# A change to a kernel

A Trainium2 kernel in raw Bass. Each change is traced through the code before it is run; then its result is given, and at the end why.

## The inputs

From the reference program:

~~~python
D_MODEL = 1024
BATCH = 1
SEQ = 1024
DEPTH = 1
DEC_BATCH = 1
DEC_SEQ = 256
PAST_LEN = 128
GRID_W = 64
CHUNK = 128
A_GROUPS = 4
A_WIDTH = 512
A_GC = A_WIDTH // A_GROUPS
POOL_WINDOWS = (2, 4, 8, 16)
B_WIDTH = 512
B_GC = B_WIDTH // len(POOL_WINDOWS)
N_HEADS = 8
N_KV_HEADS = 2
HEAD_DIM = 64
C_WIDTH = N_HEADS * HEAD_DIM
KV_WIDTH = N_KV_HEADS * HEAD_DIM
Q_BLOCK = 128
ROPE_THETA = 10000.0
ROPE_PAIRS_AXIS = HEAD_DIM // 4
D_WIDTH = 512
CONV_W = 3
N_BRANCHES = 4
A_COLS = 2 * A_WIDTH
B_COLS = B_WIDTH
C_COLS = C_WIDTH + 2 * KV_WIDTH
D_COLS = 3 * D_WIDTH
G_COLS = N_BRANCHES * D_MODEL
OFF_A = 0
OFF_B = OFF_A + A_COLS
OFF_C = OFF_B + B_COLS
OFF_D = OFF_C + C_COLS
OFF_G = OFF_D + D_COLS
N_IN = OFF_G + G_COLS
N_EXPERTS = 16
D_FF_EXPERT = 1024
EC_CAPACITY = 2
ALPHA = (2 * DEPTH) ** 0.25
BETA = (8 * DEPTH) ** -0.25
LN_EPS = 1e-5
RMS_EPS = 1e-6
kernel_name = 'hybrid_bidir_encoder_two_groups'
_drawn_inputs = setup_inputs
def setup_inputs(seed: int = 0) -> dict:
    key = jax.random.key(seed)
    ks = iter(jax.random.split(key, 40))
    def nrm(shape, scale):
        return jax.random.normal(next(ks), shape, jnp.float32) * scale
    L, D, E, F = DEPTH, D_MODEL, N_EXPERTS, D_FF_EXPERT
    return {
        'x_prompt': nrm((BATCH, SEQ, D), 1.0),
        'x_sample': nrm((DEC_BATCH, DEC_SEQ, D), 1.0),
        'c_prompt': nrm((BATCH, D), 1.0),
        'c_sample': nrm((DEC_BATCH, D), 1.0),
        'w_ada': nrm((L, D, 6 * D), 0.5 * D ** -0.5),
        'b_ada': nrm((L, 6 * D), 0.02),
        'w_in': nrm((L, D, N_IN), D ** -0.5),
        'a_ln_g': 1.0 + nrm((L, A_WIDTH), 0.02),
        'a_ln_b': nrm((L, A_WIDTH), 0.02),
        'a_ws': nrm((L, A_GROUPS, CHUNK, CHUNK), CHUNK ** -0.5),
        'a_bs': 1.0 + nrm((L, A_GROUPS, CHUNK), 0.02),
        'b_wg': nrm((L, len(POOL_WINDOWS), B_GC, B_GC), B_GC ** -0.5),
        'b_scale': 1.0 + nrm((L, B_WIDTH), 0.02),
        'c_q_g': 1.0 + nrm((L, HEAD_DIM), 0.02),
        'c_k_g': 1.0 + nrm((L, HEAD_DIM), 0.02),
        'd_conv': nrm((L, CONV_W, D_WIDTH), CONV_W ** -0.5),
        'p_a': nrm((L, A_WIDTH, D), A_WIDTH ** -0.5),
        'p_b': nrm((L, B_WIDTH, D), B_WIDTH ** -0.5),
        'p_c': nrm((L, C_WIDTH, D), C_WIDTH ** -0.5),
        'p_d': nrm((L, D_WIDTH, D), D_WIDTH ** -0.5),
        'w_o': nrm((L, D, D), BETA * D ** -0.5),
        'ln1_g': 1.0 + nrm((L, D), 0.02),
        'ln1_b': nrm((L, D), 0.02),
        'r_w': nrm((L, D, E), D ** -0.5),
        'r_b': nrm((L, E), 0.01),
        'e_w1': nrm((L, E, D, F), D ** -0.5),
        'e_w3': nrm((L, E, D, F), D ** -0.5),
        'e_w2': nrm((L, E, F, D), BETA * F ** -0.5),
        'ln2_g': 1.0 + nrm((L, D), 0.02),
        'ln2_b': nrm((L, D), 0.02),
    }
def setup_inputs(seed=0):
    import zlib
    import numpy as np
    out = dict(_drawn_inputs(seed))
    spreads = {}
    factors = {'b_ada': 4.297,
     'a_ln_g': 64.0,
     'a_ln_b': 64.0,
     'a_bs': 60.763,
     'b_scale': 50.0,
     'c_q_g': 48.327,
     'c_k_g': 48.604,
     'ln1_g': 7.636,
     'ln1_b': 7.703,
     'r_b': 64.0,
     'ln2_g': 7.608,
     'ln2_b': 8.024,
     'r_w': 4.212,
     'e_w1': 4.263,
     'e_w3': 3.973,
     'e_w2': 3.961}
    for name, (base, spread) in spreads.items():
        noise = np.random.default_rng([zlib.crc32(name.encode()), seed]).standard_normal(out[name].shape)
        drawn = base * np.exp(spread * noise) if base else spread * noise
        out[name] = __import__('jax').numpy.asarray(drawn.astype(out[name].dtype))
    for name, factor in factors.items():
        out[name] = (out[name] * factor).astype(out[name].dtype)
    return out
~~~

## The kernel

This version passes the check below. Parts that the changes do not touch are left out, as marked.

~~~python
import itertools
from contextlib import ExitStack
import numpy as np
import concourse.bass as bass
from concourse import mybir
F32 = mybir.dt.float32
U32 = mybir.dt.uint32
ALU = mybir.AluOpType
ACT = mybir.ActivationFunctionType
AX = mybir.AxisListType
ds = bass.ds
P = 128
T_PROMPT, T_SAMPLE = 1024, 256
T = T_PROMPT + T_SAMPLE
TILES = T // P
PAIRS = TILES // 2
PROMPT_PAIRS = T_PROMPT // P // 2
D = 1024
KD = D // P
# ... lines 20 to 29 left out
NE = 16
CAP_P, CAP_S = 2 * T_PROMPT // NE, 2 * T_SAMPLE // NE
CAP = CAP_P + CAP_S
# ... lines 33 to 40 left out
class Chain:
# ... lines 42 to 49 left out
        self.before, self.per = self.n, per_turn
        self.base, self.n = self.before + i * per_turn, 0
    def leave(self, turns):
        assert self.n == self.per, self.n
        self.base, self.n = 0, self.before + turns * self.per
def build(nc, x, c, w_ada, b_ada, w_in, a_ln_g, a_ln_b, a_ws, a_bs, b_wg, b_scale, c_q_g, c_k_g,
          d_conv, p_all, w_o, ln1_g, ln1_b, r_w, r_b, e_w1, e_w3, e_w2, ln2_g, ln2_b,
          rope, inv_count, out):
    with ExitStack() as ctx:
# ... lines 59 to 66 left out
        y_rows = nc.dram_tensor("y_rows", (T, D), F32, kind="Internal").ap()
        ident = sb("ident", [P, P])
# ... lines 69 to 77 left out
        small = sb("small", [P, 64])
# ... lines 79 to 83 left out
        RQ = sb("RQ", [P, 8960])
        RV = sb("RV", [P, 5120])
# ... lines 86 to 88 left out
        RC = sb("RC", [P, 2048])
        hT = R1[:, 0:10240].rearrange("p (k t) -> p k t", k=KD)
        merged = R1[:, 10240:20480].rearrange("p (k t) -> p k t", k=KD)
# ... lines 92 to 118 left out
        PS = ctx.enter_context(nc.psum_tensor("PS", [P, 8, 512], F32))
# ... lines 120 to 173 left out
        m_tile = [row(RC, s).rearrange("p (k n) -> p k n", k=KD) for s in range(2)]
# ... lines 175 to 178 left out
        PT, ST = T_PROMPT // P, T_SAMPLE // P
# ... lines 180 to 197 left out
        idx_p, idx_s = sb("idx_p", [P, NE], U32), sb("idx_s", [CAP_S, NE], U32)
        gate_p, gate_s = sb("gate_p", [P, NE]), sb("gate_s", [P, NE])
        get_idx_p, get_idx_s = sb("get_idx_p", [P, 1], U32), sb("get_idx_s", [CAP_S, 1], U32)
        add_idx_p, add_idx_s = sb("add_idx_p", [P, 1], U32), sb("add_idx_s", [P, 1], U32)
        QW = D // 4
        idx_q, quarter = sb("idx_q", [P, NE], U32), sb("quarter", [P, 1])
        top_ps = PS[:, 7, 0:2 * TK].rearrange("p (a n) -> p a n", a=2)
        flip_ps = PS[:, 6, 0:2 * NE].rearrange("p (a n) -> p a n", a=2)
        w_half = [RV[:, 0:4096].rearrange("p (k n) -> p k n", k=KD)]
        w_half += [R1[:, 4096 * c:4096 * c + 4096].rearrange("p (k n) -> p k n", k=KD) for c in (4, 3, 2, 1, 0)]
        xg_p, xg_s = RQ[:, 0:D], RQ[0:CAP_S, D:2 * D]
        xgT, gT = (RQ[:, 2048 + 1280 * i:3328 + 1280 * i].rearrange("p (k n) -> p k n", k=KD) for i in range(2))
        g2_p, g2_s = RQ[:, 4608:4608 + D], RQ[:, 5632:5632 + QW]
        out_p, out_s = RQ[:, 5888:6912], RQ[:, 6912:6912 + QW]
        silu = [RQ[:, 7168 + CAP * s:7168 + CAP * (s + 1)] for s in range(2)]
        xt_p = PS[:, 0:2, :].rearrange("p a (b n) -> p (a b) n", n=P)
        xt_s = PS[:, 2, 0:KD * CAP_S].rearrange("p (k n) -> p k n", k=KD)
        ab_ps = [PS[:, 3 + s, 0:2 * CAP].rearrange("p (a n) -> p a n", a=2) for s in range(2)]
        op_ps = [PS[:, 5 + h, :] for h in range(2)]
        os_ps = PS[:, 7, 0:QW]
        abs_ps = PS[:, 3, :].rearrange("p (m n) -> p m n", m=2)
        silu_s = RQ[:, 7488:7488 + QW]
        gs_ps = PS[:, 4, 0:QW].rearrange("p (c q n) -> p c q n", c=2, q=4)
        ln2g_b, ln2b_b = row(RY, 0), row(RY, 1)
        y_in = [row(RT, 1 + i) for i in range(5)] + [row(RW, i) for i in range(3)] + [row(RC, i) for i in range(ST)]
# ... lines 223 to 228 stand in the diff
        sample_rows_in, router_w_in = sems("sample_rows_in router_w_in")
        y_row_stored, h2_row_stored = [sem("y_row_stored0"), sem("y_row_stored1")], [sem("h2_row_stored0"), sem("h2_row_stored1")]
        merged_tile_taken, w_o_product_done, y_gated, x_added = sems("merged_tile_taken w_o_product_done y_gated x_added")
        var2_ready, rstd2_ready, x1_ready, h2_ready = sems("var2_ready rstd2_ready x1_ready h2_ready")
        h2_turned, h2T_copied, logits_done, logit_max_ready = sems("h2_turned h2T_copied logits_done logit_max_ready")
# ... lines 234 to 237 left out
        sample_ab_done, sample_silu_done, sample_g_ready = sems("sample_ab_done sample_silu_done sample_g_ready")
        sample_g_turned, sample_gT_ready = sems("sample_g_turned sample_gT_ready")
# ... lines 240 to 242 left out
        rows_gathered, xg_p_turned, xgT_p_copied, xgT_s_copied = sems("rows_gathered xg_p_turned xgT_p_copied xgT_s_copied")
        ab_done, silu_done, gT_ready, w2_product_done = sems("ab_done silu_done gT_ready w2_product_done")
        out_p_ready, out_s_ready, last_rows_in = sems("out_p_ready out_s_ready last_rows_in")
        out_p_added, out_s_added = sems("out_p_added out_s_added")
# ... lines 247 to 251 left out
        y_summed, y_mean_ready, y_squared, var3_ready = sems("y_summed y_mean_ready y_squared var3_ready")
        rstd3_ready, y_centred, last_ready = sems("rstd3_ready y_centred last_ready")
# ... lines 254 to 336 left out
        vector_own, pool_own = sems("vector_own pool_own")
        block = ctx.enter_context(nc.Block())
        def ln_cols(which, s):
            return small[:, 16 * which + 8 * s:16 * which + 8 * s + 8]
# ... lines 341 to 368 left out
        def _(sp):
# ... lines 370 to 451 left out
            def rows_turn(i, more):
                for s in range(2):
                    t = 2 * i + s
                    at = sp.snap(256 * i + P * s) if not isinstance(i, int) else 256 * i + P * s
                    if more:
                        sp.wait_ge(x_added, t + 1)
                        sp.dma_start(x_row[s], x[ds(at + 256, P), :]).then_inc(x_tile_in[s], 16)
                    sp.wait_ge(x1_scaled, t + 1)
                    sp.dma_start(y_rows[ds(at, P), :], xa_row[s]).then_inc(y_row_stored[s], 16)
                    sp.wait_ge(h2_ready, t + 1)
                    sp.dma_start(h2_rows[ds(at, P), :], h2_row[s]).then_inc(h2_row_stored[s], 16)
# ... lines 463 to 523 left out
        def _(pool):
            own = Chain(pool, pool_own)
            columns = itertools.cycle(range(16))
            def carrier():
                at = next(columns)
# ... lines 529 to 613 left out
            def power2(var_sem, rstd_sem, cols, count):
                pool.wait_ge(var_sem, count)
                pool.tensor_tensor(cols[:, 7:8], cols[:, 7:8], half[:, 0:1], ALU.pow).then_inc(rstd_sem, 1)
            def take(i, s):
                carrier()
                pool.tensor_copy(m_tile[s], merged[:, :, ds(256 * i + P * s, P)]).then_inc(merged_tile_taken, 1)
# ... lines 620 to 627 left out
                               base=1 - P, pattern=[[1, P]], channel_multiplier=1).then_inc(ident_ready, 1)
            def rows_turn(i, more):
                for s in range(2):
# ... lines 631 to 643 stand in the diff
                for dst, src in pairs:
                    own.did(pool.tensor_copy(dst, src[:, ds(e, 1)]))
                own.settle()
                carrier()
            def gather_first(dst, rows, idx, kept, wait, count):
                indexed(0, ((idx[:, :], kept),), wait, count)
                pool.indirect_dma_start(out=dst, out_offset=None, in_=rows,
                                        in_offset=bass.IndirectOffsetOnAxis(ap=idx[:, 0:1], axis=0)).then_inc(rows_gathered, 16)
            def gather(e, wait, count):
                indexed(e, ((get_idx_p[:, :], idx_p), (get_idx_s[:, :], idx_s)), wait, count)
# ... lines 654 to 663 stand in the diff
                    indexed(e, ((idx[:, :], kept),), ready, e + 1)
                    pool.indirect_dma_start(out=dst, out_offset=bass.IndirectOffsetOnAxis(ap=idx[:, 0:1], axis=0),
                                            in_=src, in_offset=None, compute_op=ALU.add).then_inc(added, 16)
            for s in range(2):
                pool.wait_ge(h2_row_stored[s], 16 * PROMPT_PAIRS)
                pool.wait_ge(y_row_stored[s], 16 * PROMPT_PAIRS)
            pool.wait_ge(top_turned, 1)
            gather_first(xg_p, h2_rows[0:T_PROMPT, :], get_idx_p, idx_p, choice_ready, 2)
            rows_turn(PAIRS - 1, False)
            for s in range(2):
                pool.wait_ge(h2_row_stored[s], 16 * PAIRS)
                pool.wait_ge(y_row_stored[s], 16 * PAIRS)
            gather_first(xg_s, h2_rows, get_idx_s, idx_s, sample_choice_ready, 3)
            gather(1, xg_s_turned, 1)
            scatter(0, True)
            n = own.n
            gather(2, xg_s_turned, 2)
            scatter(1)
            per = own.n - n
            with pool.Fori(2, NE - 1) as e:
                own.enter(e - 2, per)
                gather(e + 1, xg_s_turned, e + 1)
# ... lines 686 to 709 stand in the diff
            act.activation(rows_in[0:16, :], rows_in[0:16, :], ACT.Silu).then_inc(silu_c_done, 1)
            def keep_part1(m):
                act.wait_ge(mod_parts_done, m + 1)
                if m >= 2:
                    act.wait_ge(mod_summed, m - 1)
                act.activation(part_sb[m % 2], part_ps[m % 2], ACT.Copy).then_inc(mod_parts_copied, 1)
# ... lines 716 to 728 left out
            def keep_qk(i, s, turned=tp):
                act.wait_ge(qk_turned, 2 * i + s + 1)
                act.activation(qT[:, :, ds(i * 256 + s * P, P)], turned[s][:, 0:4, :], ACT.Copy)
                act.activation(kT[:, :, ds(i * 256 + s * P, P)], turned[s][:, 4:6, :], ACT.Copy).then_inc(qk_copied, 1)
            def exp(st):
# ... lines 734 to 741 left out
            def scale(st):
# ... lines 743 to 745 left out
                act.activation(p, p, ACT.Copy, scale=inverse[:, 2 * v + 1:2 * v + 2]).then_inc(scaled_by_act, 1)
            def turn(i, group):
                first = isinstance(i, int) and i == 0
                for s in range(2):
# ... lines 750 to 753 left out
                    act.activation(z_qkv[s][:, 0:512], z1, ACT.Copy).then_inc(z_copied, 1)
# ... lines 755 to 757 left out
                    act.activation(z_qkv[s][:, 512:768], z2, ACT.Copy).then_inc(z_copied, 1)
# ... lines 759 to 790 left out
            def copy_turned(st):
                for f, (u, b0, nb, bank) in enumerate(st.fills[:st.half]):
# ... lines 793 to 795 left out
                    act.activation(probT[st.n % 2][:, b0:b0 + nb, st.heads[u] // 4, :],
                                   PS[:, bank, 0:nb * P].rearrange("p (b n) -> p b n", n=P), ACT.Copy).then_inc(probT_by_act, 1)
            def keep_part(st):
# ... lines 799 to 804 left out
                else:
                    act.wait_ge(v_normed, TILES)
                act.activation(part2_sb, part2_ps[not st.prompt], ACT.Copy).then_inc(mod_parts_copied, 1)
            act.wait_ge(qk_rotated, TILES)
# ... lines 809 to 816 left out
            def pair(pr):
# ... lines 818 to 824 left out
                elif before.kind == "cx":
                    act.wait_ge(conv_taken, before.first + 1)
                act.activation(c1, src, ACT.Copy)
                act.activation(c2, src, ACT.Copy).then_inc(block_used, 1)
                if not pr.n:
                    act.wait_ge(mod2_rows_turned, 1)
                    act.activation(rows_in[0:64, :], modr_ps, ACT.Copy).then_inc(mod2_rows_copied, 1)
                if not curve:
                    return
                for name, c, f, t in (("P2", c1, 0, 0), ("P4", pr.c4, 1, 0), ("P5", c3, 1, 1), ("P3", c2, 0, 1)):
                    act.wait_ge(block_used, made(pr, name))
                    at = c if pr.gate else quarter_of(y0, pr.first + f, t)
                    act.activation(at, at, curve).then_inc(gate_ready, 1)
                if pr.both:
# ... lines 839 to 842 left out
                    act.activation(d2, src, ACT.Copy).then_inc(block_used, 1)
                if pr.mixed:
                    for q, name in enumerate(MIX):
# ... lines 846 to 848 left out
                        act.activation(quarter_of(y1, q // 2, q % 2), src, ACT.Copy, scale=colT[:, 76 + q // 2:77 + q // 2]).then_inc(block_used, 1)
            for pr in pairs:
                pair(pr)
            def route(part, t):
                s, sample = t % 2, t >= PT
                if part == "x1":
                    act.wait_ge(x1_ready, t + 1)
                    if t >= 2:
                        act.wait_ge(y_row_stored[s], 8 * (t - s))
                    act.activation(xa_row[s], (x1s_row if sample else x1_row)[s], ACT.Copy, scale=ALPHA).then_inc(x1_scaled, 1)
                elif part == "h":
                    act.wait_ge(h2_turned, t + 1)
                    if sample:
                        act.wait_ge(logit_parts_done, t)
                    act.activation(h2sT if sample else h2T[s], h2ts_ps if sample else h2t_ps, ACT.Copy).then_inc(h2T_copied, 1)
                elif part == "part":
                    act.wait_ge(logit_parts_done, t + 1)
                    act.activation(lpart_sb, lparts_ps if sample else lpart_ps, ACT.Copy).then_inc(logit_parts_copied, 1)
                elif part == "aff":
                    act.wait_ge(affinity_turned, t + 1)
                    row, col = t * P // HALF * 32, t * P % HALF
                    act.activation(affT[row:row + NE, col:col + P], affT_ps[row:row + NE, :], ACT.Copy).then_inc(affinity_copied, 1)
                else:
                    act.wait_ge(logit_max_ready, t + 1)
                    act.activation(aff_t[:, s, 1, :], aff_t[:, s, 0, :], ACT.Exp, bias=small[:, 2 * s:2 * s + 1],
                                   accum_out=small[:, 2 * s + 1:2 * s + 2]).then_inc(route_exp_done, 1)
            act.wait_ge(merge_added, MERGED_ADDS - 2)
# ... lines 876 to 890 stand in the diff
            for s in range(ST):
                act.wait_ge(w_o_product_done, PT + s + 1)
                act.activation(x1s_row[s], y_ps[s], ACT.Copy).then_inc(sample_y_kept, 1)
            def silu_of(e, j, n):
                act.wait_ge(ab_done, 8 * e + j + 1)
                if not (isinstance(e, int) and e == 0 and j < 2):
                    act.wait_ge(gT_ready, 8 * e + j - 1)
                act.activation(silu[j % 2][:, 0:n], ab_ps[j % 2][:, 0, 0:n], ACT.Silu).then_inc(silu_done, 1)
            def expert(e, more):
                for j in range(KD):
                    silu_of(e, j, CAP)
                if more:
                    act.wait_ge(xg_p_turned, e + 2)
                    act.activation(xgT[:, :, 0:CAP_P], xt_p, ACT.Copy).then_inc(xgT_p_copied, 1)
            route("x1", PT)
            act.wait_ge(xg_p_turned, 1)
            act.activation(xgT[:, :, 0:CAP_P], xt_p, ACT.Copy).then_inc(xgT_p_copied, 1)
# ... lines 908 to 923 left out
            silu_of(0, 7, CAP_P)
            act.wait_ge(sample_ab_done, 1)
            act.wait_ge(gT_ready, 8)
            act.activation(silu_s, abs_ps[:, 0, :], ACT.Silu).then_inc(sample_silu_done, 1)
            act.wait_ge(xg_p_turned, 2)
            act.activation(xgT[:, :, 0:CAP_P], xt_p, ACT.Copy).then_inc(xgT_p_copied, 1)
            with act.Fori(1, NE - 1) as e:
                expert(e, True)
            def summed(i):
                act.wait_ge(*y_landed[i])
                act.activation(y_in[i], y_in[i], ACT.Copy, accum_out=last_cols(i)[:, 0:1]).then_inc(y_summed, 1)
            def squared(i):
                act.wait_ge(y_mean_ready, i + 1)
                if i >= 2:
                    act.wait_ge(y_squared, i - 1)
# ... lines 939 to 953 stand in the diff
                summed(i)
            for i in range(PT, TILES):
                squared(i)
        @block.vector
        def _(dve):
# ... lines 959 to 986 left out
            dve.tensor_reduce(every32[:, :], ident[:, :].rearrange("p (a n) -> p n a", n=32)[:, 0:NE, :], AX.X, ALU.add).then_inc(mod_ready_to_multiply, 1)
# ... lines 988 to 1008 left out
            def invert(st, u):
                at = 2 * (st.n % 2) + u
                dve.wait_ge(exp_done, 2 * st.n + u + 1)
                dve.reciprocal(inverse[:, at:at + 1], sums[:, at:at + 1]).then_inc(inverse_ready, 1)
# ... lines 1013 to 1140 left out
            def summed(pr, name):
                m, src, _ = pr.block[name]
                y, f = {"u": y0, "b": y1, "bg": y0}.get(pr.kind), pr.first
                dst, c, need = {"P2": (c1 if y is None else quarter_of(y, f, 0), c1, "P1"), "P6": (c2, c2, "P1"), "P7": (c3, c2, "P6"),
                                "P4": (pr.c4 if y is None else quarter_of(y, f + 1, 0), c3, "P7"),
                                "P5": (c3 if y is None else quarter_of(y, f + 1, 1), c3, "P7"),
                                "P3": (c2 if y is None else quarter_of(y, f, 1), c2, "P5")}[name]
                dve.wait_ge(block_done, m + 1)
                dve.wait_ge(block_used, made(pr, need))
                if name == "P4" and pr.kind == "cx":
                    dst = z_conv[:, 1:1 + HT].rearrange("p (a n) -> p a n", a=2)
                elif name == "P4" and pr.branch == 2:
                    dve.wait_ge(block_used, made(pr, "p11"))
                add = dve.tensor_tensor(dst, c, src, ALU.add)
                if name == "P5":
                    own.did(add)
                    add = dve.tensor_tensor(c2, c2, src, ALU.add)
                add.then_inc(block_used, 1)
            def gated(pr, k):
                c, f, t = ((c1, 0, 0), (pr.c4, 1, 0), (c3, 1, 1), (c2, 0, 1))[k]
                at = quarter_of(merged, pr.first + f, t)
# ... lines 1162 to 1375 left out
            def rows_turn(i, grp, first=False):
# ... lines 1377 to 1421 left out
            def sample_norm(s, piece):
                t, x1 = PT + s, x1s_row[s]
# ... lines 1424 to 1443 left out
            def sort_round(rows, cols, r, n):
                at = affT[rows, 0:cols]
# ... lines 1446 to 1468 left out
            dve.tensor_tensor(idx_p[:, :], index_gap, flip_ps[:, 1, :], ALU.add).then_inc(choice_ready, 1)
            def gated_silu(e, j, n):
                dve.wait_ge(silu_done, 8 * e + j + 1)
                dve.tensor_tensor(gT[:, j, 0:n], silu[j % 2][:, 0:n], ab_ps[j % 2][:, 1, 0:n], ALU.mult).then_inc(gT_ready, 1)
            def sample_out(e, done):
                dve.wait_ge(w2_product_done, done)
                if not (isinstance(e, int) and e == 0):
                    dve.wait_ge(out_s_added, 16 * e)
                dve.scalar_tensor_tensor(out=out_s, in0=os_ps, scalar=gate_s[:, ds(e, 1)], in1=g2_s,
                                         op0=ALU.mult, op1=ALU.mult).then_inc(out_s_ready, 1)
            def prompt_out(e, done, between=None):
                for h in range(2):
                    if h and between:
                        between()
                    dve.wait_ge(w2_product_done, done + h)
                    if h == 0 and not (isinstance(e, int) and e == 0):
                        dve.wait_ge(out_p_added, 16 * e)
                    last = dve.scalar_tensor_tensor(out=out_p[:, 512 * h:512 * h + 512], in0=op_ps[h], scalar=gate_p[:, ds(e, 1)],
                                                    in1=g2_p[:, 512 * h:512 * h + 512], op0=ALU.mult, op1=ALU.mult)
                    if h == 0:
                        own.did(last)
                last.then_inc(out_p_ready, 1)
            def xs_copied(e):
                dve.wait_ge(xg_s_turned, e + 1)
                dve.tensor_copy(xgT[:, :, CAP_P:CAP], xt_s).then_inc(xgT_s_copied, 1)
# ... lines 1494 to 1517 left out
            dve.wait_ge(affinity_copied, TILES)
            for r in (0, 8):
                sort_round(slice(64, 96), T_SAMPLE, r, CAP_S)
            gated_silu(0, 6, CAP_P)
# ... lines 1522 to 1528 left out
            gated_silu(0, 7, CAP_P)
            dve.wait_ge(top_turned, 2)
            own.did(dve.tensor_copy(top_ranks[:, :, 64:80], top_ps[:, :, 64:80]))
            own.settle()
            dve.tensor_copy(gate_s[:, :], top_ranks[:, 0, 64:64 + NE]).then_inc(sample_choice_ready, 1)
# ... lines 1534 to 1545 stand in the diff
            dve.wait_ge(last_gains_in, 32)
            with dve.Fori(1, NE - 1) as e:
                own.enter(e - 1, 1)
                expert(e, True)
                own.leave(NE - 2)
            def mean(i):
                dve.wait_ge(y_summed, i + 1)
                dve.tensor_scalar(last_cols(i)[:, 1:2], last_cols(i)[:, 0:1], -1.0 / D, None, ALU.mult).then_inc(y_mean_ready, 1)
            def centred(i):
                dve.wait_ge(y_squared, i + 1)
                dve.tensor_scalar(last_cols(i)[:, 3:4], last_cols(i)[:, 2:3], 1.0 / D, LN_EPS, ALU.mult, ALU.add).then_inc(var3_ready, 1)
                y = y_in[i]
# ... lines 1558 to 1564 stand in the diff
                                         op0=ALU.mult, op1=ALU.add).then_inc(last_ready, 1)
            def chosen_half(h):
                cols = slice(512 * h, 512 * h + 512)
                dve.wait_ge(w2_product_done, 3 * NE - 1 + h)
                if not h:
                    dve.wait_ge(out_p_added, 16 * (NE - 1))
                    dve.wait_ge(chosen_rows_in, 16)
                own.did(dve.scalar_tensor_tensor(out=out_p[:, cols], in0=op_ps[h], scalar=gate_p[:, NE - 1:NE], in1=g2_p[:, cols],
                                                 op0=ALU.mult, op1=ALU.mult))
                own.settle()
# ... lines 1575 to 1603 stand in the diff
            cols = ln_cols(2, 1)
            own.did(dve.bn_aggr(cols[:, 0:2], bn2))
# ... lines 1606 to 1615 stand in the diff
        def _(pe):
            pe.wait_ge(ident_ready, 1)
            pe.wait_ge(silu_c_done, 1)
            pe.wait_ge(setup_rows_in, 64)
            pe.transpose(rows_ps, rows_in[0:80, :], ident[0:80, 0:80]).then_inc(setup_rows_turned, 1)
# ... lines 1621 to 1626 left out
            def summed(dst, part):
                for j in range(part.shape[1] // P):
                    last = pe.matmul(dst(j), part[:, j * P:(j + 1) * P], every32[:, 0:2], start=True, stop=True)
                return last
# ... lines 1631 to 1639 left out
            for m in range(5):
# ... lines 1641 to 1647 left out
                if m:
# ... lines 1649 to 1651 left out
                    summed(lambda j: mod_ps[:, 4 * MOD1_ORDER[m - 1] + j, :], part_sb[(m - 1) % 2]).then_inc(mod_summed, 1)
# ... lines 1653 to 1672 left out
            def turn(i, more=True):
                first = isinstance(i, int) and i == 0
# ... lines 1675 to 1707 left out
            pe.wait_ge(z_copied, 2 * TILES)
# ... lines 1709 to 1844 left out
            for pr in pairs:
                if pr is FIRST_OF[0]:
                    pe.wait_ge(spatial_used, TILES)
                pair(pr)
            pe.wait_ge(mod2_rows_copied, 1)
            def rows_out(i, s, between=None, at={}):
                t = 2 * i + s
                if isinstance(i, int) and t == 0:
                    pe.wait_ge(first_merged_tile_taken, 1)
                else:
                    pe.wait_ge(merged_tile_taken, t)
                if not (isinstance(i, int) and i == 0):
                    pe.wait_ge(y_gated, t - 1)
                for h in range(2):
                    for k in range(KD):
                        last = pe.matmul(y_ps[s][:, 512 * h:512 * h + 512], m_tile[s][:, k, :], (wo_first[:, k, :] if k + 1 < KD else wo_last)[:, 512 * h:512 * h + 512],
                                         start=k == 0, stop=k == KD - 1)
                        if (h, k) in at:
                            at[h, k]()
                    if h == 0 and between:
                        between()
                last.then_inc(w_o_product_done, 1)
            def turn_h(s, t, rows=h2_row, dst=h2t_ps):
                pe.wait_ge(h2_ready, t + 1)
                if not (isinstance(t, int) and t == 0):
                    pe.wait_ge(h2T_copied, t)
                for k in range(KD):
                    last = pe.transpose(dst[:, k, :], rows[s][:, k * P:(k + 1) * P], ident[:, :])
                last.then_inc(h2_turned, 1)
            def logits_part(s, t, turned=h2T, dst=lpart_ps):
                pe.wait_ge(h2T_copied, t + 1)
                if not (isinstance(t, int) and t == 0):
                    pe.wait_ge(logit_max_ready, t)
                else:
                    pe.wait_ge(router_w_in, 16)
                for k in range(KD):
                    g = 32 * (k % 4)
                    last = pe.matmul(dst[g:g + 32, :], rw_sb[:, k, :], turned[s][:, k, :], start=k < 4, stop=k >= 4)
                last.then_inc(logit_parts_done, 1)
            def logits(t, dst=logit_ps):
                pe.wait_ge(logit_parts_copied, t + 1)
                pe.matmul(dst, lpart_sb, every32[:, :], start=True, stop=True).then_inc(logits_done, 1)
            def turn_aff(s, t):
                pe.wait_ge(affinity_ready, t + 1)
                if not (isinstance(t, int) and t == 0):
                    pe.wait_ge(affinity_copied, t)
                pe.transpose(affT_ps, aff3[:, s, :], ident[:, :]).then_inc(affinity_turned, 1)
            pe.wait_ge(w_o_in, 32)
            for s in range(2):
                pe.wait_ge(block_used, last_in_bank[s] + 1)
                rows_out(0, s)
            pe.wait_ge(block_used, max(last_in_bank) + 1)
            for s in range(2):
                turn_h(s, s)
                rows_out(1, s, lambda: logits_part(s, s))
                if s:
                    turn_aff(0, 0)
                logits(s)
            with pe.Fori(2, PROMPT_PAIRS) as i:
                for s in range(2):
                    turn_h(s, 2 * i + s - 2)
                    rows_out(i, s, lambda: logits_part(s, 2 * i + s - 2))
                    turn_aff(1 - s, 2 * i + s - 3)
# ... lines 1908 to 1917 stand in the diff
            pe.transpose(top_ps[:, 1, 0:64], top_f[0:64, :], ident[0:64, 0:64]).then_inc(top_turned, 1)
            pe.wait_ge(ident_ready, 2)
            pe.wait_ge(top_copied, 1)
            pe.matmul(flip_ps, flip, top_ranks[:, :, 32:32 + NE], start=True, stop=True).then_inc(ramp_and_half2_reversed, 1)
            def turn_xp(e):
                pe.wait_ge(rows_gathered, 32 * e + (32 if not isinstance(e, int) or e else 16))
                for k in range(KD):
                    last = pe.transpose(xt_p[:, k, :], xg_p[:, k * P:(k + 1) * P], ident[:, :])
                last.then_inc(xg_p_turned, 1)
            def turn_xs(e, first=False):
                if not first:
                    pe.wait_ge(sample_choice_ready, 3)
                    pe.wait_ge(xgT_s_copied, e)
                for k in range(KD):
                    last = pe.transpose(xt_s[:, k, :], xg_s[:, k * P:(k + 1) * P], ident[0:CAP_S, 0:CAP_S])
                last.then_inc(xg_s_turned, 1)
            def gated_pair(e, j, m, n, wait):
# ... lines 1935 to 1937 left out
                for k in range(KD):
                    last = pe.matmul(ab_ps[j % 2][:, m, 0:n], w_half[c][:, k, (j % 4) * P:(j % 4 + 1) * P], xgT[:, k, 0:n],
                                     start=k == 0, stop=k == KD - 1)
                return last
            def sample_product(e):
                for k in range(KD):
                    for j in range(4):
# ... lines 1945 to 1953 stand in the diff
                pe.wait_ge(xgT_p_copied, e + 1)
                pe.wait_ge(xgT_s_copied, e + 1)
                for j in range(KD):
                    pe.wait_ge(gT_ready, 8 * e + j - 1)
                    for m in range(2):
                        last = gated_pair(e, j, m, CAP, True)
                    last.then_inc(ab_done, 1)
                if more:
                    turn_xp(e + 1)
                    turn_xs(e + 1)
                pe.wait_ge(out_s_ready, e)
# ... lines 1965 to 1968 left out
                pe.wait_ge(out_p_ready, e)
                prompt_product(e)
            def turn_top():
                pe.wait_ge(top_found, 2)
                pe.transpose(top_ps[:, 0, 64:96], top_v[64:96, :], ident[64:96, 64:96])
                pe.transpose(top_ps[:, 1, 64:96], top_f[64:96, :], ident[64:96, 64:96]).then_inc(top_turned, 1)
            between = {
# ... lines 1976 to 1978 left out
                (4, 1): lambda: logits(PT + 1, logits_ps), (5, 1): lambda: turn_aff(1, PT + 1)}
# ... lines 1980 to 1982 left out
            for j in range(KD):
                if j >= 2:
                    pe.wait_ge(gT_ready, j - 1)
                for m in range(2):
                    last = gated_pair(0, j, m, CAP_P, True)
                    if m:
                        last.then_inc(ab_done, 1)
                    if (j, m) in between:
                        between[j, m]()
            turn_top()
            for h in range(2):
# ... lines 1994 to 2014 stand in the diff
            turn_xp(1)
            turn_xs(1)
            with pe.Fori(1, NE - 1) as e:
# ... lines 2018 to 2021 left out
def rope_table():
    inv = (np.float32(10000.0) ** (-np.arange(16, dtype=np.float32) / np.float32(16))).astype(np.float32)
    tables = []
    for n in (T_PROMPT, T_SAMPLE):
        row = np.repeat(np.arange(n // 64, dtype=np.float32), 64)
        col = np.tile(np.arange(64, dtype=np.float32), n // 64)
        angle = np.concatenate([row[:, None] * inv, col[:, None] * inv], axis=-1)
        tables.append(np.stack([np.cos(angle), np.sin(angle)], axis=1))
# ... lines 2030 to 2061 left out
~~~

## The check

Each version is built for the chip and then run in the instruction-level simulator with its race detector on. The run must end, and the outputs must be finite and agree with the reference within bounds. A version can fail by a data race, a semaphore race, a deadlock, NaN or inf, wrong values, a read of memory that it has not written, or a refusal by the build. The simulator fills memory that was never written with NaN and refuses most reads of bytes that still belong to an earlier tile. The race detector takes semaphore waits and drains, with what follows from them, as order. Queue order serves between TensorE's matmuls and transposes, except in the row-tile case below; on another engine it does not order a compute instruction's write after an earlier compute instruction's read, whatever the distance. It also counts as data races, when nothing orders them, two engines on one PSUM bank and 32-partition quadrant, reads included; two matmuls from different row tiles of one tiling mode into one bank and quadrant; and two Pool instructions in which different Q7 cores both read or both write the same 16 partitions, the cores being counted from each operand's start partition. A wait on an engine's compute instruction covers its earlier compute instructions. Most reads of SBUF or PSUM bytes last written under another tensor's name are refused, padding included.

## Change 1, to the kernel above

~~~diff
--- before.py
+++ after.py
@@ -223,6 +223,7 @@
         chosen_in, y_spent = row(RY, 2), [row(RY, 3), row(RY, 4)]
         Y_LOADS = ((0,), (1,), (2, 3), (4, 5), (6, 7), (8, 9))
         nth_last = lambda i: i if i < PT else i + 1
+        nth_var = lambda i: i if i <= PT else i + 1
         mod2_by_feature, mod2_rows_turned = sems("mod2_by_feature mod2_rows_turned")
         mod2_rows_copied, mod2_rows_stored = sems("mod2_rows_copied mod2_rows_stored")
         row_constants_in, w_o_in, x1_scaled = sems("row_constants_in w_o_in x1_scaled")
@@ -631,13 +632,14 @@
                     t = 2 * i + s
                     power2(var2_ready, rstd2_ready, ln_cols(1, s), 2 * t + 1)
                     power2(var2_ready, rstd2_ready, ln_cols(2, s), 2 * t + 2)
-                    if more:
+                    if more and not (isinstance(i, int) and s):
                         pool.wait_ge(w_o_product_done, t + 1)
                         take(i + 1, s)
-            with pool.Fori(0, PAIRS - 1) as i:
+            with pool.Fori(0, PAIRS - 2) as i:
                 own.enter(i, 2)
                 rows_turn(i, True)
-                own.leave(PAIRS - 1)
+                own.leave(PAIRS - 2)
+            rows_turn(PAIRS - 2, True)
             def indexed(e, pairs, wait, count):
                 pool.wait_ge(wait, count)
                 carrier()
@@ -654,10 +656,10 @@
                 for dst, idx in ((xg_p, get_idx_p), (xg_s, get_idx_s)):
                     pool.indirect_dma_start(out=dst, out_offset=None, in_=h2_rows,
                                             in_offset=bass.IndirectOffsetOnAxis(ap=idx[:, 0:1], axis=0)).then_inc(rows_gathered, 16)
-            def scatter(e, first=False, last=False):
+            def scatter(e, first=False):
                 for idx, kept, ready, added, src, dst in (
                         (add_idx_s, idx_q, out_s_ready, out_s_added, out_s, y_rows.rearrange("t (q n) -> (t q) n", n=QW)),
-                        (add_idx_p, idx_p, out_p_ready, out_p_added, out_p, y_rows))[:1 if last else 2]:
+                        (add_idx_p, idx_p, out_p_ready, out_p_added, out_p, y_rows)):
                     if not first:
                         pool.wait_ge(added, 16 * e)
                         carrier()
@@ -686,24 +688,26 @@
                 scatter(e)
                 own.leave(NE - 3)
             def last_power(i):
-                pool.wait_ge(var3_ready, nth_last(i) + 1)
+                pool.wait_ge(var3_ready, nth_var(i) + 1)
                 rstd = last_cols(i)[:, 3:4]
                 pool.tensor_tensor(rstd, rstd, half[:, 0:1], ALU.pow).then_inc(rstd3_ready, 1)
             indexed(NE - 1, ((add_idx_p[:, :], idx_p),), out_p_added, 16 * (NE - 1))
             pool.indirect_dma_start(out=chosen_in, out_offset=None, in_=y_rows,
                                     in_offset=bass.IndirectOffsetOnAxis(ap=add_idx_p[:, 0:1], axis=0)).then_inc(chosen_rows_in, 16)
-            for i in range(4):
+            indexed(NE - 1, ((add_idx_s[:, :], idx_q),), out_s_added, 16 * (NE - 1))
+            for i in range(PT - 1):
                 last_power(i)
-            scatter(NE - 1, last=True)
-            for i in range(4, PT):
-                last_power(i)
-            power2(var3_ready, rstd3_ready, ln_cols(2, 1), PT + 1)
+            pool.wait_ge(out_s_ready, NE)
+            pool.indirect_dma_start(out=y_rows.rearrange("t (q n) -> (t q) n", n=QW), out_offset=bass.IndirectOffsetOnAxis(ap=add_idx_s[:, 0:1], axis=0),
+                                    in_=out_s, in_offset=None, compute_op=ALU.add).then_inc(out_s_added, 16)
+            last_power(PT - 1)
+            last_power(PT)
+            power2(var3_ready, rstd3_ready, ln_cols(2, 1), PT + 2)
             pool.wait_ge(out_stored, 16 * PT)
             pool.wait_ge(last_ready, PT + 1)
             pool.indirect_dma_start(out=out, out_offset=bass.IndirectOffsetOnAxis(ap=add_idx_p[:, 0:1], axis=0),
                                     in_=out_p, in_offset=None).then_inc(chosen_rows_stored, 16)
-            for i in range(PT, TILES):
-                last_power(i)
+            last_power(PT + 1)
         @block.scalar
         def _(act):
             act.wait_ge(setup_rows_in, 64)
@@ -876,15 +880,26 @@
             act.activation(m_tile[0], merged[:, :, 0:P], ACT.Copy).then_inc(first_merged_tile_taken, 1)
             act.wait_ge(affT_filled, 1)
             route("x1", 0)
-            for t in range(PT):
+            for t in range(PT - 2):
                 route("h", t)
                 if t:
                     route("exp", t - 1)
-                if t + 1 < PT:
-                    route("x1", t + 1)
+                route("x1", t + 1)
                 route("part", t)
                 if t:
                     route("aff", t - 1)
+            route("h", PT - 2)
+            route("exp", PT - 3)
+            route("part", PT - 2)
+            route("x1", PT - 1)
+            act.wait_ge(w_o_product_done, PT)
+            act.wait_ge(merged_tile_taken, TILES - 2)
+            act.activation(m_tile[1], merged[:, :, T - P:T], ACT.Copy).then_inc(merged_tile_taken, 1)
+            route("aff", PT - 3)
+            route("exp", PT - 2)
+            route("h", PT - 1)
+            route("aff", PT - 2)
+            route("part", PT - 1)
             route("exp", PT - 1)
             route("aff", PT - 1)
             act.wait_ge(h2_ready, PT)
@@ -939,15 +954,17 @@
                 act.activation(y_spent[i % 2], y_in[i], ACT.Square, bias=last_cols(i)[:, 1:2], accum_out=last_cols(i)[:, 2:3]).then_inc(y_squared, 1)
             for j in range(KD):
                 silu_of(NE - 1, j, CAP)
-                if j == 4:
+                if j == 3:
                     summed(0)
                     summed(1)
-                elif j > 4:
-                    squared(j - 5)
-                    summed(j - 3)
-            for i in range(5, PT):
-                squared(i - 2)
-                summed(i)
+                elif j > 3 and j % 2 == 0:
+                    squared(3 * j // 2 - 6)
+                    summed(3 * j // 2 - 4)
+                    squared(3 * j // 2 - 5)
+                elif j > 3:
+                    summed((3 * j - 9) // 2)
+                    squared((3 * j - 11) // 2)
+                    summed((3 * j - 7) // 2)
             squared(PT - 2)
             squared(PT - 1)
             for i in range(PT, TILES):
@@ -1534,12 +1551,13 @@
             dve.tensor_scalar(idx_q[:, :], top_ranks[:, 1, 64:64 + NE], 4.0, quarter[:, 0:1], ALU.mult, ALU.add).then_inc(sample_choice_ready, 1)
             dve.tensor_copy(idx_s[:, :], top_ranks[0:CAP_S, 1, 64:64 + NE]).then_inc(sample_choice_ready, 1)
             dve.wait_ge(last_rows_in, 80)
-            prompt_out(0, 1)
-            xs_copied(0)
-            dve.wait_ge(sample_silu_done, 1)
-            dve.tensor_tensor(silu_s, silu_s, abs_ps[:, 1, :], ALU.mult).then_inc(sample_g_ready, 1)
-            dve.wait_ge(sample_g_turned, 1)
-            dve.tensor_copy(gT[:, :, CAP_P:CAP].rearrange("p (q c) n -> p c q n", c=2), gs_ps).then_inc(sample_gT_ready, 1)
+            def sample_g():
+                xs_copied(0)
+                dve.wait_ge(sample_silu_done, 1)
+                dve.tensor_tensor(silu_s, silu_s, abs_ps[:, 1, :], ALU.mult).then_inc(sample_g_ready, 1)
+                dve.wait_ge(sample_g_turned, 1)
+                dve.tensor_copy(gT[:, :, CAP_P:CAP].rearrange("p (q c) n -> p c q n", c=2), gs_ps).then_inc(sample_gT_ready, 1)
+            prompt_out(0, 1, sample_g)
             dve.wait_ge(sample_choice_ready, 1)
             sample_out(0, 3)
             xs_copied(1)
@@ -1558,7 +1576,7 @@
                 dve.scalar_tensor_tensor(out=y, in0=y, scalar=last_cols(i)[:, 1:2], in1=ln2g_b,
                                          op0=ALU.add, op1=ALU.mult).then_inc(y_centred, 1)
             def finished(i):
-                dve.wait_ge(rstd3_ready, nth_last(i) + 1)
+                dve.wait_ge(rstd3_ready, nth_var(i) + 1)
                 dve.wait_ge(y_centred, i + 1)
                 y = y_in[i]
                 dve.scalar_tensor_tensor(out=y, in0=y, scalar=last_cols(i)[:, 3:4], in1=ln2b_b,
@@ -1575,29 +1593,42 @@
                 own.did(dve.tensor_tensor(out_p[:, cols], out_p[:, cols], chosen_in[:, cols], ALU.add))
                 own.settle()
                 own.did(dve.bn_stats(bn2[:, 6 * h:6 * h + 6], out_p[:, cols]))
-            def step(i):
-                centred(i)
-                if i:
-                    finished(i - 1)
-                if i + 2 < PT:
-                    mean(i + 2)
             for j in range(KD):
                 gated_silu(NE - 1, j, CAP)
-                if j == 4:
+                if j == 3:
                     mean(0)
                     mean(1)
-                elif j > 4:
-                    step(j - 5)
-            step(3)
+                elif j == 4:
+                    centred(0)
+                    mean(2)
+                    centred(1)
+                elif j == 5:
+                    finished(0)
+                    mean(3)
+                    centred(2)
+                    finished(1)
+                    mean(4)
+                elif j == 6:
+                    centred(3)
+                    finished(2)
+                    mean(5)
+                    centred(4)
+                elif j == 7:
+                    finished(3)
+                    mean(6)
+                    centred(5)
+                    finished(4)
+                    mean(7)
+            centred(6)
             sample_out(NE - 1, 3 * NE - 2)
-            step(4)
-            step(5)
+            finished(5)
+            centred(7)
+            finished(6)
+            finished(7)
             chosen_half(0)
-            step(6)
-            step(7)
-            finished(PT - 1)
-            mean(PT)
-            mean(PT + 1)
+            for i in range(PT, TILES):
+                mean(i)
+            centred(PT)
             chosen_half(1)
             own.settle()
             own.did(dve.tensor_copy(carry[:, 0:1], half[:, 0:1]))
@@ -1606,10 +1637,9 @@
             own.settle()
             dve.tensor_scalar(cols[:, 7:8], cols[:, 1:2], LN_EPS, None, ALU.add).then_inc(var3_ready, 1)
             centre(out_p, out_p, cols, ln2g_b)
-            dve.wait_ge(rstd3_ready, PT + 1)
+            dve.wait_ge(rstd3_ready, PT + 2)
             spread(out_p, cols, ln2b_b, last_ready)
-            for i in range(PT, TILES):
-                centred(i)
+            centred(PT + 1)
             for i in range(PT, TILES):
                 finished(i)
         @block.tensor
@@ -1908,10 +1938,10 @@
                     logits(2 * i + s - 2)
             turn_h(0, PT - 2)
             rows_out(PROMPT_PAIRS, 0, at={
-                (0, 0): lambda: turn_aff(1, PT - 3), (0, 1): lambda: logits_part(0, PT - 2), (0, 3): lambda: logits(PT - 2),
-                (1, 2): lambda: turn_h(1, PT - 1), (1, 4): lambda: logits_part(1, PT - 1), (1, 5): lambda: turn_aff(0, PT - 2),
-                (1, 6): lambda: logits(PT - 1)})
-            rows_out(PROMPT_PAIRS, 1, at={(0, 0): lambda: turn_aff(1, PT - 1)})
+                (0, 5): lambda: logits_part(0, PT - 2), (0, 7): lambda: logits(PT - 2), (1, 1): lambda: turn_aff(1, PT - 3),
+                (1, 4): lambda: turn_h(1, PT - 1), (1, 5): lambda: turn_aff(0, PT - 2), (1, 6): lambda: logits_part(1, PT - 1),
+                (1, 7): lambda: logits(PT - 1)})
+            rows_out(PROMPT_PAIRS, 1, at={(0, 1): lambda: turn_aff(1, PT - 1)})
             pe.wait_ge(top_found, 1)
             pe.wait_ge(affinity_copied, PT)
             pe.transpose(top_ps[:, 0, 0:64], top_v[0:64, :], ident[0:64, 0:64])
@@ -1945,9 +1975,13 @@
                         last = pe.matmul(os_ps[32 * j:32 * j + 32, :], gT[:, k, CAP_P:CAP], w_half[4 + j // 2][:, k, QW * (j % 2):QW * (j % 2) + QW],
                                          start=k == 0, stop=k == KD - 1)
                 last.then_inc(w2_product_done, 1)
-            def prompt_product(e, between=None):
+            def prompt_product(e, between=None, at={}):
                 for h in range(2):
+                    if h and between:
+                        between()
                     for k in range(KD):
+                        if (h, k) in at:
+                            at[h, k]()
                         last = pe.matmul(op_ps[h], gT[:, k, 0:CAP_P], w_half[4 + h][:, k, :], start=k == 0, stop=k == KD - 1)
                     last.then_inc(w2_product_done, 1)
             def expert(e, more):
@@ -1994,21 +2028,23 @@
                 pe.wait_ge(expert_half_in[4 + h], 16)
             pe.wait_ge(gT_ready, 8)
             pe.wait_ge(choice_ready, 2)
-            prompt_product(0)
-            pe.wait_ge(rows_gathered, 32)
-            pe.wait_ge(logit_max_ready, TILES)
-            turn_xs(0, True)
-            pe.wait_ge(xgT_s_copied, 1)
-            for m in range(2):
-                for k in range(KD):
-                    for q in range(4):
-                        last = pe.matmul(abs_ps[32 * q:32 * q + 32, m, :], xgT[:, k, CAP_P:CAP], w_half[2 * (q // 2) + m][:, k, QW * (q % 2):QW * (q % 2) + QW],
-                                         start=k == 0, stop=k == KD - 1)
-            last.then_inc(sample_ab_done, 1)
-            pe.wait_ge(sample_g_ready, 1)
-            for c in range(2):
-                last = pe.transpose(gs_ps[:, c, :, :].rearrange("p q n -> p (q n)"), silu_s[:, P * c:P * c + P], ident[:, :])
-            last.then_inc(sample_g_turned, 1)
+            def sample_gated():
+                pe.wait_ge(rows_gathered, 32)
+                pe.wait_ge(logit_max_ready, TILES)
+                turn_xs(0, True)
+                pe.wait_ge(xgT_s_copied, 1)
+                for m in range(2):
+                    for k in range(KD):
+                        for q in range(4):
+                            last = pe.matmul(abs_ps[32 * q:32 * q + 32, m, :], xgT[:, k, CAP_P:CAP], w_half[2 * (q // 2) + m][:, k, QW * (q % 2):QW * (q % 2) + QW],
+                                             start=k == 0, stop=k == KD - 1)
+                last.then_inc(sample_ab_done, 1)
+            def turn_sample_g():
+                pe.wait_ge(sample_g_ready, 1)
+                for c in range(2):
+                    last = pe.transpose(gs_ps[:, c, :, :].rearrange("p q n -> p (q n)"), silu_s[:, P * c:P * c + P], ident[:, :])
+                last.then_inc(sample_g_turned, 1)
+            prompt_product(0, sample_gated, {(1, 4): turn_sample_g})
             pe.wait_ge(sample_gT_ready, 1)
             pe.wait_ge(sample_choice_ready, 3)
             sample_product(0)
~~~

### Trace

1. Hunks, in order.
- `nth_var`: new index map for var3_ready and rstd3_ready.
- Pool `rows_turn`/Fori: three trips and an unrolled i=3 that leaves out the take of tile 9 (m_tile[1], merged_tile_taken).
- `scatter`: loses `last`.
- Pool tail: add_idx_s is filled earlier; the order of powers on last_cols and the sample scatter changes.
- Act routing: tail unrolled, plus the copy of tile 9 into m_tile[1].
- Act last expert: summed/squared start at j=3.
- DVE: `sample_g` runs between the halves of `prompt_out(0)`; last-expert steps are reordered; centred(8) precedes the chosen variance.
- PE: `at` slots of tile 8 move; `prompt_product` gains `between`/`at`; sample work goes inside it (banks 2, 3, 4 beside 5, 6).

2. merged_tile_taken now has two incrementers. Pool takes tile 1 in code left out (the old count of 9 for PE's last wait implies it), tiles 2 to 7 in trips i=0,1,2, and tile 8 from `rows_turn(3, True)` with s=0: 8 increments. Act waits `merged_tile_taken, TILES - 2` = 8 and then makes the ninth. PE's wait for tile 8 is 8, for tile 9 it is 9. Act's increment cannot come before the eighth, so each value has one source. The semaphore suspicion ends at Act's own wait.

3. Data of tile 9. m_tile[1] was last read by PE for tile 7; `w_o_product_done, PT` = 8 is that product's count. It was last written by Pool for tile 7, covered by the wait of 8. Act itself waited only for `MERGED_ADDS - 2` merge adds; is merged complete in columns T-P:T? Pool's queue is strict FIFO, its old take of tile 9 had no merge wait inside the loop, and Act's wait of 8 follows Pool's eighth take. Whatever Pool waited on earlier therefore reaches Act. That earlier wait stands in lines left out. The operand, an SBUF to SBUF fp32 copy, is legal on ScalarE.

4. Chain count on Pool: two takes per trip match `own.enter(i, 2)`, and `leave(PAIRS - 2)` adds 6. The unrolled carrier counts after it in absolute terms. No assertion is upset.

5. Deadlock between Act and PE around tiles 6 to 9? Act: h6, exp5, part6, x1 7, take 9, aff5, exp6, h7, aff6, part7, exp7, aff7. PE:
- turn_h 6, then rows_out of tile 8, which needs merged 8 and y_gated 7.
- (0,5) logits_part 6 needs h2T_copied 7: Act's h6.
- (0,7) logits 6 needs part6, which follows (0,5).
- (1,1) turn_aff 5 needs exp5 and affinity_copied 5: done.
- (1,4) turn_h 7 needs h2_ready 8; no printed Act step after x1 7 feeds it.
- (1,5) turn_aff 6 needs exp6 and affinity_copied 6; Act reaches them once (1,1) has turned 5.
- (1,6) logits_part 7 needs h7, which stands before aff6 on Act.
- (1,7) logits 7 needs part7, after aff6, which (1,5) released.

Tile 9 then needs merged 9, given already. x1 7 needs `y_row_stored` 8*(7-1)=48, that is tiles 1, 3 and 5. There is no printed cycle; DVE's own order in `rows_turn` is left out.

6. Buffers in that reorder. Act rewrites lpart_sb in part7 after logits_part 7, issued after logits 6, and PE matmuls complete in program order. lpart_ps is rewritten after logit_max_ready 7, which implies part6 was copied. h2t_ps has `h2T_copied, t`; affT_ps has `affinity_copied, t`. h2T[1] was read by logits_part 5, before turn_h 7. All ordered. At (1,7) the slot runs after the final matmul, but `last` still names the matmul, so w_o_product_done is attached properly.

7. DVE `prompt_out(0, 1, sample_g)` against PE. PE: h=0 gives w2_product_done 1; then sample_gated turns xg_s and waits xgT_s_copied 1. DVE, after reading op_ps[0], copies it. PE multiplies, sample_ab_done; Act makes silu_s; DVE makes sample_g_ready while PE has run h=1, k=0..3. At (1,4) PE transposes and goes on to count 2. DVE copies gs_ps, then waits 2. rows_gathered 32 needs sample_choice_ready 3, issued on DVE before `prompt_out`. No circle.

8. Overlaps there. DVE writes `gT[:, :, CAP_P:CAP]` while PE may read `gT[:, k, 0:CAP_P]` for k=4..7: columns 128..159 against 0..127 of each 160-wide row, disjoint bytes. Banks: op_ps[0] is 5, being read by DVE, while PE writes 2, 3, 4 and 6. Banks 3 and 4 were ab_ps, released by `gT_ready, 8`; Act and DVE touch bank 3 in turn through sample_silu_done. The open group in bank 6 is not disturbed: the Trainium skill's PSUM page limits the clearing by a group's first matmul to its own bank, and the transposes go to bank 4. silu_s begins at 7488, where silu[1] ends. g2 and out regions are not touched. The two halves still add counts 1 and 2, the sample product 3.

9. Last expert on Act:
- j=3: summed 0, 1.
- j=4: squared 0, summed 2, squared 1.
- j=5: summed 3, squared 2, summed 4.
- j=6: squared 3, summed 5, squared 4.
- j=7: summed 6, squared 5, summed 7.
- Then squared 6, 7.

Each index occurs once, in order. DVE's means 0, 1 follow gated 3; mean 2 at j=4 precedes squared 2; means 3, 4 at j=5 precede squared 3, 4; mean 5 at j=6 precedes squared 5; means 6, 7 at j=7 precede the tail. Act's silu_of(j) waits gating only through j-2, and DVE's steps at j need nothing later than Act's own work at j. It cannot stall. y_spent keeps its two-back wait.

10. Counts at the end. DVE var3_ready: centred 0..7 make 8, centred(8) 9, the chosen rows 10, centred(9) 11. Pool waits 1..8, 9, `PT + 2` = 10, and `nth_var(9)+1` = 11; rstd3_ready rises in the same order. finished(8) waits 9, spread 10, finished(9) 11. last_ready is still 8, spread 9, then 10, 11, so any unseen `nth_last` use keeps its meaning.

11. Pool blocking. It needs centred(6) before the sample scatter; DVE issues centred(6) before `sample_out(NE - 1, ...)`. finished(5) wants rstd 6, already given. centred(8) waits y_squared 9, which needs the sample rows loaded after that scatter, which Pool issues before last_power(7). Before the output DMA Pool waits last_ready 9, from spread, whose power 10 precedes. last_power(9) follows that DMA and DVE's centred(9) follows spread: no circle.

12. add_idx_s is rewritten after `out_s_added, 16 * (NE - 1)` = 240, all 15 earlier scatters landed, and `indexed` settles it before the DMA. add_idx_p is not altered again. The gather into chosen_in reads prompt rows while the sample add changes rows of the sample; no shared bytes.

13. Nothing found fails. The riskiest new access is Act's read of the last merged tile and write of m_tile[1]; it is closed by `act.wait_ge(w_o_product_done, PT)` with `act.wait_ge(merged_tile_taken, TILES - 2)`. The remaining doubt is in unseen SP and DVE waits. The forecast is that the version should pass.

Verdict before the run: it passes the check (chance of passing: 84 in 100).

### Result

The version passed the check. It also gave the right result on a Trainium2 chip.

## Why change 1 passed

A near version failed with a data race:

~~~text
RaceCondition: Single-core race (core 0)
WRITE(small) without proper synchronization with prior op WRITE(small) which is Pool instruction #476, but this WRITE is only synchronized with Pool instructions through #475.
Prior Instruction I-997 :  PL TensorTensor wait:S[var3_ready]>=9 out=[dt.float32@small_set+47:[[64, 128], [1, 1]]] in=[dt.float32@small_set+47:[[64, 128], [1, 1]], dt.float32@half_set:[[16, 128], [1, 1]]] op=AluOpType.pow  update:S[rstd3_ready]++1
[cut]
~~~

From that version to this one:

~~~diff
--- before.py
+++ after.py
@@ -224,4 +224,5 @@
         Y_LOADS = ((0,), (1,), (2, 3), (4, 5), (6, 7), (8, 9))
         nth_last = lambda i: i if i < PT else i + 1
+        nth_var = lambda i: i if i <= PT else i + 1
         mod2_by_feature, mod2_rows_turned = sems("mod2_by_feature mod2_rows_turned")
         mod2_rows_copied, mod2_rows_stored = sems("mod2_rows_copied mod2_rows_stored")
@@ -688,5 +689,5 @@
                 own.leave(NE - 3)
             def last_power(i):
-                pool.wait_ge(var3_ready, nth_last(i) + 1)
+                pool.wait_ge(var3_ready, nth_var(i) + 1)
                 rstd = last_cols(i)[:, 3:4]
                 pool.tensor_tensor(rstd, rstd, half[:, 0:1], ALU.pow).then_inc(rstd3_ready, 1)
@@ -701,11 +702,11 @@
                                     in_=out_s, in_offset=None, compute_op=ALU.add).then_inc(out_s_added, 16)
             last_power(PT - 1)
-            power2(var3_ready, rstd3_ready, ln_cols(2, 1), PT + 1)
+            last_power(PT)
+            power2(var3_ready, rstd3_ready, ln_cols(2, 1), PT + 2)
             pool.wait_ge(out_stored, 16 * PT)
             pool.wait_ge(last_ready, PT + 1)
             pool.indirect_dma_start(out=out, out_offset=bass.IndirectOffsetOnAxis(ap=add_idx_p[:, 0:1], axis=0),
                                     in_=out_p, in_offset=None).then_inc(chosen_rows_stored, 16)
-            for i in range(PT, TILES):
-                last_power(i)
+            last_power(PT + 1)
         @block.scalar
         def _(act):
@@ -1576,5 +1577,5 @@
                                          op0=ALU.add, op1=ALU.mult).then_inc(y_centred, 1)
             def finished(i):
-                dve.wait_ge(rstd3_ready, nth_last(i) + 1)
+                dve.wait_ge(rstd3_ready, nth_var(i) + 1)
                 dve.wait_ge(y_centred, i + 1)
                 y = y_in[i]
@@ -1637,5 +1638,5 @@
             dve.tensor_scalar(cols[:, 7:8], cols[:, 1:2], LN_EPS, None, ALU.add).then_inc(var3_ready, 1)
             centre(out_p, out_p, cols, ln2g_b)
-            dve.wait_ge(rstd3_ready, PT + 1)
+            dve.wait_ge(rstd3_ready, PT + 2)
             spread(out_p, cols, ln2b_b, last_ready)
             centred(PT + 1)
~~~

The change lets DVE run `centred(PT)` before the chosen rows' variance, so `var3_ready` rises to 8 for tiles 0 to 7, to 9 for `centred(PT)`, to 10 for the `tensor_scalar` on `cols[:, 7:8]`, and to 11 for `centred(PT + 1)`. Pool must count in that order. It does so by `last_power(PT)` placed first, `power2(var3_ready, rstd3_ready, ln_cols(2, 1), PT + 2)`, and by waits of `nth_var(i) + 1`, which is 9 for `PT` and 11 for `PT + 1`.

The near version kept `PT + 1` for that `power2`. Its message shows exactly this Pool `pow`, I-997, with `wait:S[var3_ready]>=9` on column 47, which is 16*2 + 8 + 7. Count 9 came from `centred(PT)`, so the power could run before the variance was written. The later write is likely DVE's `dve.tensor_scalar(cols[:, 7:8], ...)`, ordered with Pool only through #475.

Waiting for 10 makes that DVE write itself the releasing increment. `dve.wait_ge(rstd3_ready, PT + 2)` likewise makes `spread` wait for the tenth power, not for tile `PT`'s. The rule comes from the message and the code: a counted wait orders only the increments up to its count, so the count of each wait must reach its own increment in the producer's order.

The trace in hindsight. The forecast was right. Step 10 decided it: it counted 8, 9, 10 and 11 on `var3_ready` and matched Pool's and DVE's waits, which is the place where the near version broke. Step 13 put the greatest risk elsewhere, on the copy into `m_tile[1]`; that copy holds too. Step 3 rested on a merge wait in left-out lines, step 2 on tile 1's take there, and step 5 left DVE's `rows_turn` order open; the passing run settles these for the check, and the right result on a chip agrees.

To carry over. When a change moves one producer of a shared counting semaphore past another, list the increments in their new order and recount every wait on that semaphore and on the one its consumers raise in turn.
